# A change to a kernel

A Trainium2 kernel in raw Bass. Each change is traced through the code before it is run; then its result is given, and at the end why.

## The inputs

From the reference program:

~~~python
D_MODEL = 1024
BATCH = 1
SEQ = 1024
DEPTH = 4
DEC_BATCH = 1
DEC_SEQ = 32
PAST_LEN = 512
CHUNK = 64
N_MIXERS = 3
Q_BLOCK = 128
EPS = 1e-6
NEG = -1e30
MIX_W = D_MODEL
MEM_TOKENS = 256
MEM_HEADS = 4
MEM_HEAD_DIM = 64
MEM_W = MEM_HEADS * MEM_HEAD_DIM
BRANCH_W = MIX_W - MEM_W
GATE_W = MIX_W
A_HEADS = 12
A_HEAD_DIM = 64
A_BAND_CHUNKS = 8
A_PAST_ROWS = A_BAND_CHUNKS * CHUNK
A_REL_CLIP = 128
B_HEADS = 6
B_HEAD_DIM = 64
B_V_DIM = 2 * B_HEAD_DIM
C_HEADS = 12
C_NOPE = 64
C_ROPE = 32
C_V = 64
C_Q_LORA = 384
C_KV_LORA = 256
ROPE_BASE = 10000.0
N_A = (DEPTH + 2) // 3
N_B = (DEPTH + 1) // 3
N_C = DEPTH // 3
IN_A = 3 * A_HEADS * A_HEAD_DIM + MEM_W + GATE_W
IN_B = 2 * B_HEADS * 2 * B_HEAD_DIM + B_HEADS * B_V_DIM + MEM_W + GATE_W
IN_C = C_Q_LORA + C_KV_LORA + C_ROPE + MEM_W + GATE_W
kernel_name = "hybrid_chunk_stream_encoder_step"
~~~

The reference program's inputs, by name, type and shape:

~~~text
x_prompt: float32 [1, 1024, 1024]
x_sample: float32 [1, 32, 1024]
cache_a_k: float32 [2, 1, 512, 12, 64]
cache_a_v: float32 [2, 1, 512, 12, 64]
cache_b_k: float32 [1, 1, 512, 6, 2, 64]
cache_b_v: float32 [1, 1, 512, 6, 128]
cache_c_lat: float32 [1, 1, 512, 256]
cache_c_rope: float32 [1, 1, 512, 32]
cache_mem_k: float32 [4, 1, 256, 4, 64]
cache_mem_v: float32 [4, 1, 256, 4, 64]
mem_prompt: float32 [1, 256, 1024]
norm_g: float32 [4, 1024]
final_g: float32 [1024]
mem_norm_g: float32 [4, 1024]
w_mem_kv: float32 [4, 1024, 512]
w_out: float32 [4, 1024, 1024]
w_in_a: float32 [2, 1024, 3584]
rel_bias_a: float32 [2, 257, 12]
w_in_b: float32 [1, 1024, 3584]
lambda_b: float32 [1, 4, 64]
subln_g_b: float32 [1, 128]
w_in_c: float32 [1, 1024, 1952]
q_norm_g_c: float32 [1, 384]
kv_norm_g_c: float32 [1, 256]
w_uq_c: float32 [1, 384, 1152]
w_ukv_c: float32 [1, 256, 1536]
~~~

## The kernel

This version passes the check below. Parts that the changes do not touch are left out, as marked.

~~~python
import math
from contextlib import ExitStack
import numpy as np
import concourse.bass as bass
from concourse import mybir
F32 = mybir.dt.float32
F32R = mybir.dt.float32r
ALU = mybir.AluOpType
ACT = mybir.ActivationFunctionType
D = 1024
KT = D // 128
SEQ, DEC, PAST = 1024, 32, 512
TOK = SEQ + DEC
KEYS = TOK + PAST
MEMT = 256
CHUNK_TOK = TOK // 3
CHUNK_KEY = KEYS // 4
DEPTH, CHUNK = 4, 64
BAND = 640
EPS = 1e-6
NEG = -1e30
Q_LORA, KV_LORA, ROPE = 384, 256, 32
# ... lines 23 to 28 left out
G_NORM, G_FINAL, G_MEM, G_SUB, G_Q, G_KV = 0, 32, 40, 72, 73, 76
N_GAINS = 78
# ... lines 31 to 34 left out
        self.width = segs[-1][1] + segs[-1][2]
# ... lines 36 to 40 left out
        self.job, self.g, self.tiles, self.chunks = job, g, tiles, chunks
# ... lines 42 to 46 left out
        self.n, self.kind, self.layer, self.index, self.tile = n, kind, layer, index, tile
        self.v_turned, self.sides = [], {}
# ... lines 49 to 51 left out
        self.n, self.weight, self.k_tiles, self.what = n, weight, k_tiles, what
        self.a, self.cols, self.dst, self.job = a, cols, dst, job
        self.chunk, self.chunks, self.bank = chunk, chunks, bank
        self.before = None
# ... lines 56 to 73 left out
    both = [b for b in range(spans[0][0], spans[1][1]) if all(x <= b < y for x, y in spans)]
    alone = [[b for b in range(x, y) if b not in both] for x, y in spans]
    column = lambda b, t: 128 * (b - spans[t][0])
    chunks = []
# ... lines 78 to 102 left out
        for at in sorted(x[5] for x in cells):
# ... lines 104 to 110 left out
    kind = job.kind
# ... lines 112 to 137 left out
THIRDS, QUARTERS, KEY_QUARTERS = (token_chunks(TOK, CHUNK_TOK), token_chunks(TOK, TOK // 4),
# ... lines 139 to 146 left out
class Plan:
    def __init__(self):
        self.order = []
        self.weights = []
        self.sides = []
# ... lines 152 to 160 left out
    def phase(self, name, **more):
        more["before"] = dict(turns=self.n_turns, scores=self.n_scores, unit=self.unit_done,
                              side=self.sides[-1] if self.sides else None)
        self.order.append(("phase", self.n_phases, name, more))
        self.n_phases += 1
    def weight(self, source, index, k_tiles, late=False):
        n = len(self.weights)
        self.weights.append((source, index, k_tiles, late))
        return n
# ... lines 170 to 179 left out
        j.before = self.jobs[-1] if self.jobs else None
        j.stored_before = self.stored
        if kind in "AB":
# ... lines 183 to 197 left out
    def side(self, weight, k_tiles, what, a, cols, dst, job, chunk, chunks, bank):
        s = Side(len(self.sides), weight, k_tiles, what, a, cols, dst, job, chunk, chunks, bank)
        s.before, s.unit_before = self.bank_held[bank], self.unit_done
        self.bank_held[bank] = s
        self.sides.append(s)
        return s
    def operand_sides(self, job, bank_of):
        out = []
        for what, kt, chunks in OPERANDS[job.kind]:
            w = job.operand_weights[what]
            job.sides[what] = [self.side(w, kt, what, a, n, None, job, c, len(chunks), bank_of(len(out) + c))
                               for c, (a, n) in enumerate(chunks)]
            out += job.sides[what]
# ... lines 211 to 217 stand in the diff
            self.used(s.weight)
    def scores(self, u, t):
# ... lines 220 to 226 left out
        tile.n, tile.after, tile.at = n, max(found) if found else None, 512 * banks[0]
# ... lines 228 to 234 left out
        u.chunks[c].a, u.chunks[c].p = self.n_turns, self.n_pairs
        self.n_turns += 1
        self.n_pairs += 1
        self.order.append(("turn", u, c))
    def v_turn(self, job, v):
# ... lines 240 to 245 stand in the diff
        self.n_turns += 1
        self.order.append(("bsum", u))
    def stream(self, jobs, late=()):
        order = self.order
# ... lines 250 to 262 left out
        if first.kind in "AB":
# ... lines 264 to 287 left out
        order = self.order
        job, n = u.job, len(u.chunks)
        at = job.units.index(u)
        following = next((j for j in jobs if j.n == job.n + 1), None)
        parts = [[] for _ in range(n)]
# ... lines 293 to 352 left out
        if at == 3 and following is not None and n == 2:
            order.append(("conv", following, 1))
# ... lines 355 to 361 stand in the diff
        x["gates"] = [p.weight("w8", w8 + i, KT) for i in range(8)]
        x["mq"] = [p.weight("w8", w8 + 8 + i, KT) for i in range(2)]
        w8 += 10
# ... lines 365 to 370 left out
        else:
            x["pairs"] = [{what: p.weight("w8", w8 + 3 * i + c, KT) for c, what in enumerate("qkv")}
                          for i in range(6)]
            w8 += 18
# ... lines 375 to 389 stand in the diff
        mixers = [p.job(kind, layer, i, i) for i in range(6)]
        for j, w in zip(memory, x["mq"]):
# ... lines 392 to 406 left out
        if kind == "C":
# ... lines 408 to 417 left out
            p.phase("key_rope")
            for s in p.operand_sides(mixers[0], lambda c: c % 2):
                p.part(s, 0, 1)
# ... lines 421 to 426 stand in the diff
        for f in range(2, KT):
# ... lines 428 to 436 stand in the diff
    def __init__(self, sem):
        self.sem, self.value, self.final, self.values = sem, 0, 0, {}
    def mark(self, *key, by=1):
        self.value += by
        self.values[key] = self.value
        return self.sem
    def upto(self, *key):
        return self.sem, self.values.get(key, 0) if not self.final else self.values[key]
    def all(self):
        return self.sem, self.final
class Counting:
    def __getattr__(self, name):
        return self
    def __call__(self, *args, **more):
# ... lines 451 to 457 stand in the diff
        size = 4 * int(np.prod(free))
        where = place[0] if at is None else at
        if at is None:
            place[0] += -(-size // 32) * 32
        return nc.alloc_sbuf_tensor_at(name, [128, *free], dtype, offset=where)
    h_at = place[0]
    h_flat = sbuf("h_split", [2 * KT * TOK], F32R)
    y_sb = sbuf("y_sb", [KT, TOK])
    w_at = place[0]
    w_raw = sbuf("w_raw", [2, KT * 128])
    w_hi = sbuf("w_hi", [2, KT * 128], F32R)
    w_lo = sbuf("w_lo", [2, KT * 128], F32R)
    qkv_at = place[0]
    q_sp = sbuf("q_split", [2, TOK], F32R)
# ... lines 472 to 479 stand in the diff
    q_raw = sbuf("q_raw", [TOK], at=qo_at)
    b_squares = sbuf("b_squares", [2, 256], at=qo_at + 4 * TOK)
    b_rstd = sbuf("b_rstd", [2, 256], at=qo_at + 4 * TOK + 2048)
# ... lines 483 to 490 left out
    gains = sbuf("gains", [N_GAINS])
    slopes = sbuf("slopes", [6])
    recip = sbuf("recip", [256])
    stat = sbuf("stat", [40])
    small = sbuf("small", [8])
    w_rest = sbuf("w_rest", [6, KT * 128], F32, at=w_at)
# ... lines 497 to 503 stand in the diff
    ko_at = cq_at + 6 * TOK
    ko_v = h_flat[:, ko_at:ko_at + 2 * KEYS].rearrange("p (s t) -> p s t", s=2)
    qe_raw = sbuf("q_even_raw", [TOK], F32, at=h_at + 4 * (ko_at + 2 * KEYS))
# ... lines 507 to 514 left out
        return v_hi[0:rows, block:block + n, :, 0:64], v_lo[0:rows, block:block + n]
    pairs = lambda x: x.rearrange("p (a b) -> p a b", a=2)
# ... lines 517 to 525 stand in the diff
    acc = [ctx.enter_context(nc.psum_tensor(f"acc{i}", [128, 512], F32)) for i in range(2)]
    pair_banks = [s_ps[i // 2][:, 512 * (i % 2):512 * (i % 2) + 512] for i in range(4)] + [t[:, :] for t in t_ps]
    signals = []
    def signal(name):
        signals.append(Signal(ctx.enter_context(nc.semaphore(name))))
# ... lines 531 to 537 stand in the diff
    pair_ready, pair_read = signal("pair_ready"), signal("pair_read")
    operand_hi, operand_lo = signal("operand_hi"), signal("operand_lo")
    vcached_hi, vcached_lo = signal("vcached_hi"), signal("vcached_lo")
    turned, turned_hi, turned_lo = signal("turned"), signal("turned_hi"), signal("turned_lo")
    pv_done, o_gated, o_read = signal("pv_done"), signal("o_gated"), signal("o_read")
# ... lines 543 to 552 left out
    squared, summed, logged, rooted = signal("squared"), signal("summed"), signal("logged"), signal("rooted")
    x_squared, x_added, out_sq_added = signal("x_squared"), signal("x_added"), signal("out_sq_added")
    normed, normed_hi, normed_lo = signal("normed"), signal("normed_hi"), signal("normed_lo")
    normed_stored = [signal(f"normed_stored{i}") for i in range(2)]
    y_hi, y_lo = signal("y_hi"), signal("y_lo")
    x_reloaded = [signal(f"x_reloaded{f}") for f in range(KT)]
    out_ready, out_added, x_stored = signal("out_ready"), signal("out_added"), signal("x_stored")
    memkv_stored, rotated = signal("memkv_stored"), signal("rotated")
    latcache_loaded, rope_loaded, latcache_hi, latcache_lo = (
        signal(n) for n in ("latcache_loaded", "rope_loaded", "latcache_hi", "latcache_lo"))
    keys_roped = signal("keys_roped")
    plan = course()
    out_tile = {w: (m["layer"], f) for t in plan.order if t[0] == "phase" and t[2] == "out"
                for m in (t[3],) for f, w in enumerate(m["weights"])}
    pair_weights = {w: t[3]["layer"] for t in plan.order if t[0] == "phase" and t[2] == "pair"
# ... lines 568 to 578 stand in the diff
        if what == "final":
            return [], D, THIRDS, [(y_sb[:, k, :], G_FINAL + k, None, None, y_out[k * 128:(k + 1) * 128, :])
                                   for k in range(KT)]
        if what == "cq":
            return [c_tmp[:, k, :] for k in range(3)], Q_LORA, THIRDS, [
                (c_tmp[:, k, :], G_Q + k, cq_v[:, 0, k, :], cq_v[:, 1, k, :], None) for k in range(3)]
# ... lines 585 to 593 stand in the diff
            return (slice(0, 256), slice(0, 2 * MEMT)) if part == 0 else (slice(256, TOK), None)
        return (slice(0, 512), slice(0, 512)) if part == 0 else (slice(512, TOK), slice(512, KEYS))
    def splits_of(job, part):
        if job.kind == "C":
            half, quarters = TOK // 2, slice(2 * part, 2 * part + 2)
# ... lines 599 to 606 left out
        if k is not None:
            out.append((raw[1][:, k], k_sp[:, 0, k], k_sp[:, 1, k]))
# ... lines 609 to 617 stand in the diff
        at = 32 + 2 * (u.n % 4) + t
# ... lines 619 to 621 left out
    def sync_program(sp):
# ... lines 623 to 629 stand in the diff
            if name == "wload":
                n = item[1]
                source, index, kt, late = plan.weights[n]
                if late:
                    sp.wait_ge(*operand_lo.upto(plan.last_job[KINDS.index("C")].n, 1))
                if n >= 2:
# ... lines 636 to 661 stand in the diff
                elif what == "latents":
                    sp.wait_ge(*o_read.upto(more["before"]["unit"].n))
                    sp.dma_start(c_cache[:, :, :], lat_cache).then_inc(latcache_loaded.mark("lat", by=16), 16)
                    sp.dma_start(rope_sb[:, :], rope_in).then_inc(rope_loaded.mark("rope", by=16), 16)
                    sp.dma_start(raw[1][64:96, TOK:KEYS], rope_cache).then_inc(rope_loaded.mark("rope", by=16), 16)
                elif what == "key_rope":
                    sp.wait_ge(*rotated.upto("keys", 2))
                    sp.dma_start(rope_out, raw[1][64:96, 0:TOK]).then_inc(k_stored.mark("rope", by=16), 16)
# ... lines 670 to 735 left out
    def scalar_program(act):
# ... lines 737 to 739 left out
        norm_before = None
        def read_side(s):
# ... lines 742 to 754 left out
            if what == "ck":
                act.activation(raw[1][0:64, cols], src[0:64, 0:s.cols], ACT.Copy)
                act.activation(ko_raw[0:64, s.chunk, :], src[64:128, 0:s.cols], ACT.Copy).then_inc(side_read.mark(s.n), 1)
# ... lines 758 to 764 stand in the diff
                dst = c_tmp[:, s.dst, cols]
            elif what in ("mq", "q"):
                dst, scale = q_raw[:, cols], SCALE_64
            else:
                dst = raw[1 if what == "k" else 0][:, cols]
            act.activation(dst, src[:, 0:s.cols], func, scale=scale).then_inc(side_read.mark(s.n), 1)
        def norm(ph, what, layer):
            tiles, width, chunks, steps = norm_plan(what, layer)
            n = sum(c for _, c in chunks)
# ... lines 774 to 780 stand in the diff
                if what == "lat" and k < 2:
                    act.wait_ge(*normed_lo.upto(*norm_before))
                act.activation(raw[k % 2][:, 0:n], tile, ACT.Square).then_inc(squared.mark(ph, k), 1)
            if tiles:
                act.wait_ge(*summed.upto(ph, len(tiles) - 1))
            elif what == "h" and layer == 0:
# ... lines 787 to 802 stand in the diff
                n = item[1]
# ... lines 804 to 809 left out
                act.activation(w_hi[:, n % 2, 0:wide], w_raw[:, n % 2, 0:wide], ACT.Copy).then_inc(whi_made.mark(n), 1)
# ... lines 811 to 819 stand in the diff
                        act.wait_ge(*x_stored.upto(layer - 1, KT - 1))
                    for i in range(6):
                        a, n = THIRDS[i % 3]
                        act.wait_ge(*pair_ready.upto(layer, i))
                        act.activation(y_sb[:, 6 + i // 3, a:a + n], pair_banks[i][:, 0:n], ACT.Silu).then_inc(
                            pair_read.mark(layer, i), 1)
                elif what == "key_rope":
                    act.wait_ge(*normed_stored[0].upto(norm_before[0], 0))
                    act.wait_ge(*normed_stored[1].upto(norm_before[0], 1))
                    act.wait_ge(*normed_lo.upto(*norm_before))
                    act.wait_ge(*keys_roped.upto("lo"))
                elif what == "out":
                    layer = more["layer"]
                    act.wait_ge(*o_read.upto(more["before"]["unit"].n))
                    if more["before"]["unit"].job.kind == "B":
# ... lines 835 to 840 stand in the diff
                _, s, part, parts = item
                if part == parts - 1 and s.what not in ("uqe", "uqo"):
                    read_side(s)
            elif name == "S":
                _, u, t = item
# ... lines 846 to 856 left out
            elif name == "turn":
                _, u, c = item
                chunk = u.chunks[c]
                act.wait_ge(*turned.upto(chunk.a))
                if chunk.p >= 2:
                    act.wait_ge(*pv_done.upto(chunk.p - 2))
                for i, (rows, c0, n) in enumerate(chunk.rects):
                    ins = act.activation(pt[0:rows, chunk.p % 2, 0, c0:c0 + n], t_ps[chunk.a % 2][0:rows, c0:c0 + n], ACT.Copy)
                ins.then_inc(turned_hi.mark(chunk.a), 1)
# ... lines 866 to 871 stand in the diff
                        act.wait_ge(*side_read.upto(job.sides["mq"][-1].n))
                        act.wait_ge(*kcache_loaded.upto(job.n))
                    elif job.kind == "C":
                        act.wait_ge(*side_read.upto(job.sides["ck"][-1].n))
                        act.wait_ge(*side_turned.upto(job.sides["uqo"][-1].n))
                    else:
                        act.wait_ge(*side_read.upto(job.sides["k"][-1].n))
# ... lines 879 to 919 left out
            elif name == "square":
                _, layer, f = item
# ... lines 922 to 926 left out
                if f >= 2:
                    act.wait_ge(*out_sq_added.upto(layer, f - 1))
                act.activation(raw[min(f, 1)][:, 0:TOK], y_sb[:, f, :], ACT.Square).then_inc(squared.mark("out", layer, f), 1)
    def vector_program(dve):
# ... lines 931 to 937 stand in the diff
        dve.wait_ge(*lam_exps.upto(0))
        dve.scalar_tensor_tensor(out=neg_lam, in0=small[:, 6:7], scalar=-LAM_INIT, in1=small[:, 5:6],
                                 op0=ALU.add, op1=ALU.subtract).then_inc(lam_set.mark(0), 1)
        dve.tensor_scalar(sub_gain, gains[:, G_SUB:G_SUB + 1], 1.0 - LAM_INIT, None, ALU.mult).then_inc(lam_set.mark(1), 1)
        dve.wait_ge(*lam_set.upto(1))
        norm_key = None
        last_gate = None
        def rotate(key, x, dst, tmp):
# ... lines 946 to 948 left out
            dve.tensor_tensor(dst[64:96], dst[64:96], tmp[64:96], ALU.add).then_inc(rotated.mark(*key, 2), 1)
        for item in plan.order:
            name = item[0]
            if name == "phase":
                _, ph, what, more = item
                if what == "norm":
# ... lines 955 to 964 stand in the diff
                            dve.wait_ge(*normed_stored[n % 2].upto(ph, n - 2))
# ... lines 966 to 985 stand in the diff
                    dve.wait_ge(*rope_loaded.upto("rope"))
                    dve.tensor_copy(lat_v[:, 0, :, TOK:KEYS], c_cache[:, :, :]).then_inc(latcache_hi.mark(0), 1)
                elif what == "key_rope":
                    dve.wait_ge(*normed_stored[0].upto(norm_key, 0))
                    dve.wait_ge(*normed_stored[1].upto(norm_key, 1))
                    dve.wait_ge(*normed_lo.upto(norm_key, 1))
# ... lines 992 to 995 left out
                            dve.tensor_copy(keys[row:row + 32, 0, :], raw[1][64:96, :]).then_inc(keys_roped.mark("hi", i), 1)
# ... lines 997 to 1002 left out
                        dve.tensor_copy(keys[96:128, 1, :], keys[64:96, 1, :].bitcast(F32)).then_inc(keys_roped.mark("lo"), 1)
# ... lines 1004 to 1017 left out
            elif name == "part":
# ... lines 1019 to 1021 left out
                if s.what in ("uqe", "uqo") and part == parts - 1:
                    half, cols = TOK // 2, slice(s.a, s.a + s.cols)
                    if s.what == "uqe":
                        dst = qe_raw[:, cols]
                    else:
                        dst = qo_raw[:, s.a // half, s.a % half:s.a % half + s.cols]
                    if s.chunk == 0:
                        dve.wait_ge(*operand_lo.upto(s.job.before.n, 1))
# ... lines 1030 to 1035 stand in the diff
                for c, (a, n) in enumerate(THIRDS):
                    x = y_sb[:, f, a:a + n]
                    dve.wait_ge(*out_ready.upto(layer, f, c))
                    dve.tensor_tensor(x, acc[(3 * f + c) % 2][:, 0:n], x, ALU.add).then_inc(out_added.mark(layer, f, c), 1)
# ... lines 1040 to 1139 left out
    def pool_program(pool):
        norm_key = None
        pool.memset(ones[:, :], 1.0)
        pool.memset(eps_sb, EPS).then_inc(ones_set.mark(0), 1)
        for item in plan.order:
            name = item[0]
            if name == "wsplit":
# ... lines 1147 to 1149 left out
                pool.tensor_tensor(w_lo[:, n % 2, 0:wide], w_raw[:, n % 2, 0:wide],
                                   w_hi[:, n % 2, 0:wide].bitcast(F32), ALU.subtract).then_inc(wlo_made.mark(n), 1)
            elif name == "phase":
                _, ph, what, more = item
                if what == "norm":
                    norm_key = ph
# ... lines 1156 to 1170 stand in the diff
                    pool.wait_ge(*operand_hi.upto(job.n, part, i))
                    pool.tensor_tensor(lo, x, hi.bitcast(F32), ALU.subtract).then_inc(operand_lo.mark(job.n, part), 1)
            elif name == "vconv":
                job = item[1]
                pool.wait_ge(*vcached_hi.upto(job.n))
                hi, lo = halves_of_v(job.kind, 128, 8, 4)
                pool.tensor_tensor(lo, cached_v, hi.bitcast(F32), ALU.subtract).then_inc(vcached_lo.mark(job.n), 1)
            elif name == "square":
                _, layer, f = item
# ... lines 1180 to 1183 left out
    def tensor_program(pe):
        pe.wait_ge(*consts_loaded.upto("consts"))
        pe.wait_ge(*ones_set.upto(0))
        norms = {}
# ... lines 1188 to 1197 left out
        def sums(chunks, squares, first, last):
            for c, (a, n) in enumerate(chunks):
                ins = pe.matmul(pair_banks[c][:, 0:n], ones[:, :], squares[:, a:a + n], start=first, stop=last)
            return ins
# ... lines 1202 to 1213 left out
        for item in plan.order:
            name = item[0]
            if name == "phase":
                _, ph, what, more = item
                before = more.get("before")
                if what == "norm":
                    norms[more["what"]] = ph
                    tiles, _, chunks, _ = norm_plan(more["what"], more.get("layer", 0))
                    if tiles and before["scores"]:
                        pe.wait_ge(*scores_biased.upto(before["scores"] - 1, 1))
                    for k in range(len(tiles)):
                        pe.wait_ge(*squared.upto(ph, k))
# ... lines 1226 to 1234 stand in the diff
                elif what == "key_rope":
                    pe.wait_ge(*normed_lo.upto(norms["cq"], 2))
                    pe.wait_ge(*normed_lo.upto(norms["lat"], 1))
# ... lines 1238 to 1246 left out
            elif name == "outtile":
                _, layer, f, w = item
                pe.wait_ge(*wlo_made.upto(w))
                for c, (a, n) in enumerate(THIRDS):
                    i = 3 * f + c
                    if i >= 8:
                        pe.wait_ge(*out_added.upto(layer, (i - 2) // 3, (i - 2) % 3))
                    for k in range(KT):
                        for y, (ws, xs) in enumerate(PASSES):
                            ins = pe.matmul(acc[i % 2][:, 0:n], (w_hi, w_lo)[ws][:, w % 2, 128 * k:128 * k + 128],
# ... lines 1257 to 1280 stand in the diff
            elif name == "S":
                _, u, t = item
# ... lines 1283 to 1392 left out
    half = ROPE // 2
# ... lines 1394 to 1403 left out
def kernel(**inputs):
# ... lines 1405 to 1410 left out
    cols = lambda first: slice(first, first + 128)
    w8 = []
    for layer in range(DEPTH):
        w8 += [_weight_tile(a["w_mem_kv"][layer], cols(128 * t)) for t in range(4)]
    swapped = np.r_[ROPE // 2:ROPE, 0:ROPE // 2]
    for layer, kind in enumerate(KINDS):
# ... lines 1417 to 1437 left out
        x_in=_feature_tiles(np.concatenate([a["x_prompt"][0], a["x_sample"][0]])),
        mem_in=_feature_tiles(a["mem_prompt"][0]),
        w8=np.stack(w8),
# ... lines 1441 to 1454 left out
    outs = dict(y_out=(D, TOK), k_a=(2, 6, 128, PAST + DEC), v_a=(2, 6, 128, PAST + DEC), k_b=(6, 128, TOK),
                v_b=(6, 128, TOK), lat_out=(KV_LORA, TOK), rope_out=(ROPE, TOK), memkv_out=(128, 16, MEMT))
    nc = bacc.Bacc("TRN2", target_bir_lowering=False, num_devices=1, dynamic_dma_scratch_size=1024)
    aps = {}
    for name in list(arrays):
        arrays[name] = np.ascontiguousarray(arrays[name])
        aps[name] = nc.dram_tensor(name, arrays[name].shape, F32, kind="ExternalInput").ap()
# ... lines 1462 to 1467 stand in the diff
    back = lambda x: x.reshape(-1, x.shape[-1]).T
    k_a, v_a = (np.stack([back(r[n][j]) for j in range(2)]) for n in ("k_a", "v_a"))
    k_b, v_b = back(r["k_b"]), back(r["v_b"])
    lat, rope = r["lat_out"].T, r["rope_out"].T
    mem = r["memkv_out"].reshape(128, DEPTH, 2, 2, MEMT).transpose(1, 2, 4, 3, 0).reshape(DEPTH, 2, 1, MEMT, 4, 64)
# ... lines 1473 to 1480 left out
~~~

## The check

Each version is built for the chip and then run in the instruction-level simulator with its race detector on. The run must end, and the outputs must be finite and agree with the reference within bounds. A version can fail by a data race, a semaphore race, a deadlock, NaN or inf, wrong values, a read of memory that it has not written, or a refusal by the build. The simulator fills memory that was never written with NaN and refuses most reads of bytes that still belong to an earlier tile. The race detector takes semaphore waits and drains, with what follows from them, as order. Queue order serves between TensorE's matmuls and transposes, except in the row-tile case below; on another engine it does not order a compute instruction's write after an earlier compute instruction's read, whatever the distance. It also counts as data races, when nothing orders them, two engines on one PSUM bank and 32-partition quadrant, reads included; two matmuls from different row tiles of one tiling mode into one bank and quadrant; and two Pool instructions in which different Q7 cores both read or both write the same 16 partitions, the cores being counted from each operand's start partition. A wait on an engine's compute instruction covers its earlier compute instructions. Most reads of SBUF or PSUM bytes last written under another tensor's name are refused, padding included.

## Change 1, to the kernel above

~~~diff
--- before.py
+++ after.py
@@ -211,7 +211,7 @@
         return out
     def part(self, s, part, parts):
         self.order.append(("part", s, part, parts))
-        if part == parts - 1 and s.chunk == s.chunks - 1:
+        if part == parts - 1 and s.chunk == s.chunks - 1 and s.what != "mem":
             if s.what in ("k", "v"):
                 self.order.append((s.what + "store", s.job))
             self.last_side[s.weight] = s
@@ -240,6 +240,9 @@
         job.v_turned.append(self.n_turns)
         self.n_turns += 1
         self.order.append(("vt", job, v))
+    def memory(self, layer, t):
+        n = len(self.sides)
+        self.part(self.side(None, KT, "mem", 0, MEMT, 4 * layer + t, None, t, 4, n % 2), 0, 1)
     def sum_of_squares(self, u):
         u.sum_turn = self.n_turns
         self.sum_turns[self.n_turns] = u
@@ -355,7 +358,6 @@
 def course():
     p = Plan()
     w8 = 16
-    mem = [p.weight("w8", i, KT) for i in range(16)]
     layers = []
     for layer, kind in enumerate(KINDS):
         x = dict(kind=kind)
@@ -375,15 +377,21 @@
         x["out"] = [p.weight("w8", w8 + i, KT, late=kind == "C" and i < 2) for i in range(KT)]
         w8 += KT
         layers.append(x)
-    p.order += [("wload", 0), ("wload", 1)]
+    p.phase("memload", layer=0)
+    p.phase("xload")
+    p.order += [("wload", 0), ("wload", 1), ("msplit", 0, 0), ("msplit", 0, 1)]
+    p.phase("norm", what="mem")
+    p.order += [("mnorm", 0, k) for k in range(KT)] + [("msplit", 0, 2), ("msplit", 0, 3)]
+    for t in range(2):
+        p.memory(0, t)
     p.split(0)
+    for t in range(2, 4):
+        p.memory(0, t)
+    p.phase("memstore", layer=0)
     p.split(1)
-    p.phase("norm", what="mem")
     p.phase("xsum")
-    for n, w in enumerate(mem):
-        p.part(p.side(w, KT, "mem", 0, MEMT, n, None, 0, 1, n % 2), 0, 1)
-    p.phase("xsummed")
     p.phase("norm", what="h", layer=0)
+    p.order += [("hhi", p.n_phases - 1, k) for k in range(KT)]
     for layer, x in enumerate(layers):
         kind = x["kind"]
         memory = [p.job("M", layer, j, 6 + j) for j in range(2)]
@@ -421,6 +429,8 @@
             p.stream(mixers, x["out"][:2])
         else:
             p.stream(memory + mixers)
+        if layer < DEPTH - 1:
+            p.phase("memload", layer=layer + 1)
         p.phase("out", layer=layer, weights=x["out"])
         p.used(*x["out"][:2])
         p.order += [("square", layer, 0), ("square", layer, 1)]
@@ -428,9 +438,21 @@
             p.order.append(("outtile", layer, f, x["out"][f]))
             p.used(x["out"][f])
             p.order.append(("square", layer, f))
-        p.order.append(("outsum", layer))
+            if f < 6 and layer < DEPTH - 1:
+                k = 2 * (f - 2)
+                p.order += [("msplit", layer + 1, f - 2), ("mnorm", layer + 1, k), ("mnorm", layer + 1, k + 1)]
+        p.order.append(("outsum", layer, 0))
+        if layer < DEPTH - 1:
+            p.memory(layer + 1, 0)
+        p.order.append(("outsum", layer, 1))
         if layer < DEPTH - 1:
             p.phase("norm", what="h", layer=layer + 1)
+            ph = p.n_phases - 1
+            for t in range(1, 4):
+                p.memory(layer + 1, t)
+                p.order.append(("hhi", ph, t - 1))
+            p.phase("memstore", layer=layer + 1)
+            p.order += [("hhi", ph, k) for k in range(3, KT)]
     p.phase("norm", what="final", layer=DEPTH)
     return p
 class Signal:
@@ -451,7 +473,7 @@
         return self
 def encoder(nc, x_in, mem_in, w8, wc_q, wc_kv, gains_in, lambda_in, rel_in, kcache, vcache, lat_cache,
             rope_cache, memk_cache, memv_cache, ident_in, dist_in, cmask_in, rope_in, slope_in,
-            y_out, k_a, v_a, k_b, v_b, lat_out, rope_out, memkv_out, x_scr):
+            y_out, k_a, v_a, k_b, v_b, lat_out, rope_out, memkv_out, x_scr, rstd_scr):
     ctx = ExitStack()
     place = [-(-nc.sbuf_base // 64) * 64]
     def sbuf(name, free, dtype=F32, at=None):
@@ -472,8 +494,17 @@
     k_sp = sbuf("k_split", [2, KEYS], F32R)
     v_flat = sbuf("v_split", [3 * 13 * 128], F32R)
     c_tmp = sbuf("c_latents", [6, TOK], F32, at=qkv_at)
+    mw_raw = sbuf("mw_raw", [4, KT * 128], F32, at=qkv_at)
+    mw_lo = sbuf("mw_lo", [4, KT * 128], F32R, at=qkv_at)
+    mw_hi = sbuf("mw_hi", [4, KT * 128], F32R, at=qkv_at + 16 * KT * 128)
+    mem_kv = sbuf("mem_kv", [4, MEMT], F32, at=qkv_at + 32 * KT * 128)
+    mem_rstd = sbuf("mem_rstd", [MEMT], F32, at=qkv_at + 32 * KT * 128 + 16 * MEMT)
+    assert qkv_at + 32 * KT * 128 + 20 * MEMT <= place[0]
     raw = [sbuf("raw0", [KEYS]), sbuf("raw1", [KEYS])]
     c_cache = sbuf("c_cache", [2, PAST], at=place[0])
+    mem_x = sbuf("mem_x", [KT, MEMT], F32, at=place[0])
+    mem_lo = sbuf("mem_lo", [KT, MEMT], F32R, at=place[0])
+    mem_hi = sbuf("mem_hi", [KT, MEMT], F32R, at=place[0] + 4 * KT * MEMT)
     prob = sbuf("prob", [PROB])
     qo_at = place[0]
     qo_sp = sbuf("q_odd_split", [2, TOK], F32R)
@@ -497,7 +528,6 @@
     assert place[0] <= nc.sbuf_usable_end, place[0]
     neg_lam, eps_sb, sub_gain = small[:, 0:1], small[:, 1:2], small[:, 2:3]
     h_v = h_flat[:, :].rearrange("p (s k t) -> p s k t", s=2, k=KT)
-    memh_v = h_flat[:, :].rearrange("p (s f) -> p s f", s=2)
     lat_v = h_flat[:, 0:4 * KEYS].rearrange("p (s k t) -> p s k t", s=2, k=2)
     cq_at = 4 * KEYS
     cq_v = h_flat[:, cq_at:cq_at + 6 * TOK].rearrange("p (s k t) -> p s k t", s=2, k=3)
@@ -517,9 +547,6 @@
     rope_v = pairs(rope_sb[:, :])
     qo_raw = w_rest[:, 4:6, Q_LORA:Q_LORA + TOK // 2]
     ko_raw = w_rest[:, 0:4, Q_LORA:Q_LORA + CHUNK_KEY]
-    y_flat = y_sb[:, :, :].rearrange("p k t -> p (k t)")
-    mem_x = y_flat[:, 0:KT * MEMT].rearrange("p (k t) -> p k t", k=KT)
-    mem_kv = prob[:, 0:16 * MEMT].rearrange("p (n t) -> p n t", n=16)
     rstd = rstd_sb[:, :]
     s_ps = [ctx.enter_context(nc.psum_tensor(f"scores{i}", [128, 1024], F32)) for i in range(2)]
     t_ps = [ctx.enter_context(nc.psum_tensor(f"turned{i}", [128, 512], F32)) for i in range(2)]
@@ -531,7 +558,10 @@
         return signals[-1]
     consts_loaded = signal("consts_loaded")
     ones_set, lam_dots, lam_exps, lam_set = (signal(n) for n in ("ones_set", "lam_dots", "lam_exps", "lam_set"))
-    mem_loaded, x_tail_loaded, x_head_loaded = (signal(n) for n in ("mem_loaded", "x_tail_loaded", "x_head_loaded"))
+    mem_loaded, rstd_stored = signal("mem_loaded"), signal("rstd_stored")
+    mw_loaded = [signal(f"mw_loaded{i}") for i in range(4)]
+    mw_hi_made, mw_lo_made = signal("mw_hi_made"), signal("mw_lo_made")
+    mem_normed, mem_hi_made, mem_lo_made = signal("mem_normed"), signal("mem_hi_made"), signal("mem_lo_made")
     w_loaded = [signal(f"w_loaded{i}") for i in range(2)]
     whi_made, wlo_made = signal("whi_made"), signal("wlo_made")
     side_ready, side_read, side_turned = signal("side_ready"), signal("side_read"), signal("side_turned")
@@ -568,11 +598,7 @@
                     for w in t[3]["weights"]}
     def norm_plan(what, layer):
         if what == "mem":
-            steps = [(mem_x[:, k, :], G_MEM + 8 * i + k,
-                      memh_v[:, 0, (8 * i + k) * MEMT:(8 * i + k + 1) * MEMT],
-                      memh_v[:, 1, (8 * i + k) * MEMT:(8 * i + k + 1) * MEMT], None)
-                     for i in range(DEPTH) for k in range(KT)]
-            return [mem_x[:, k, :] for k in range(KT)], D, [(0, MEMT)], steps
+            return [mem_x[:, k, :] for k in range(KT)], D, [(0, MEMT)], []
         if what == "h":
             return [], D, THIRDS, [(y_sb[:, k, :], G_NORM + 8 * layer + k, h_v[:, 0, k, :], h_v[:, 1, k, :], None)
                                    for k in range(KT)]
@@ -585,9 +611,7 @@
         return [c_tmp[:, 3 + k, :] for k in range(2)], KV_LORA, THIRDS, [
             (c_tmp[:, 3 + k, :], G_KV + k, lat_v[:, 0, k, 0:TOK], lat_v[:, 1, k, 0:TOK],
              lat_out[k * 128:(k + 1) * 128, :]) for k in range(2)]
-    def norm_slot(what, n):
-        if what == "mem":
-            return raw[n % 2][:, MEMT * (n // 2 % 4):MEMT * (n // 2 % 4) + MEMT], 8
+    def norm_slot(n):
         return raw[n % 2][:, 0:TOK], 2
     def key_parts(job, part):
         if job.kind == "M":
@@ -609,9 +633,13 @@
         return out
     def moving(s):
         if s.what == "mem":
-            return lambda x, k: memh_v[:, x, (8 * (s.dst // 4) + k) * MEMT:(8 * (s.dst // 4) + k + 1) * MEMT]
+            return lambda x, k: (mem_hi, mem_lo)[x][:, k, :]
         src = cq_v if s.what in ("uqe", "uqo") else lat_v if s.what in ("ck", "cv") else h_v
         return lambda x, k: src[:, x, k, s.a:s.a + s.cols]
+    def stationary(s):
+        if s.what == "mem":
+            return mw_hi[:, s.dst % 4, :], mw_lo[:, s.dst % 4, :]
+        return w_hi[:, s.weight % 2, :], w_lo[:, s.weight % 2, :]
     def stat_at(u, t):
         return 4 * (u.n % 2) + 2 * t
     def sum_square(u, t):
@@ -623,7 +651,6 @@
         for dst, src in ((ident[:, :], ident_in), (gains[:, :], gains_in), (slopes[:, :], slope_in),
                          (lam[:, :], lambda_in.partition_broadcast(128))):
             sp.dma_start(dst, src).then_inc(consts_loaded.mark("consts", by=16), 16)
-        sp.dma_start(mem_x, mem_in).then_inc(mem_loaded.mark("mem", by=16), 16)
         norm_key = None
         for item in plan.order:
             name = item[0]
@@ -636,26 +663,38 @@
                     sp.wait_ge(*wlo_made.upto(n - 2))
                 src = dict(w8=w8, wc_q=wc_q, wc_kv=wc_kv)[source][index]
                 sp.dma_start(w_raw[:, n % 2, 0:128 * kt], src).then_inc(w_loaded[n % 2].mark(n, by=16), 16)
-                if n == 1:
-                    sp.dma_start(y_sb[:, 2:KT, :], x_in[:, 2:KT, :]).then_inc(x_tail_loaded.mark("x", by=16), 16)
             elif name == "phase":
                 _, ph, what, more = item
                 if what == "norm":
                     norm_key = ph
+                    if more["what"] == "mem":
+                        sp.wait_ge(*rooted.upto(ph))
+                        sp.dma_start(rstd_scr, mem_rstd[:, :]).then_inc(rstd_stored.mark("mem", by=16), 16)
                     for n, step in enumerate(norm_plan(more["what"], more.get("layer", 0))[3]):
                         if step[4] is not None:
                             sp.wait_ge(*normed.upto(ph, n))
                             sp.dma_start(step[4], raw[n % 2][:, 0:TOK]).then_inc(
                                 normed_stored[n % 2].mark(ph, n, by=16), 16)
-                elif what == "xsum":
-                    sp.wait_ge(*normed.upto(norm_key, 31))
-                    sp.dma_start(y_sb[:, 0:2, :], x_in[:, 0:2, :]).then_inc(x_head_loaded.mark("x", by=16), 16)
-                elif what == "xsummed":
-                    sp.wait_ge(*side_read.upto(15))
-                    sp.dma_start(memkv_out, mem_kv).then_inc(memkv_stored.mark("mem", by=16), 16)
+                elif what == "memload":
+                    layer = more["layer"]
+                    if layer:
+                        sp.wait_ge(*pv_done.upto(more["before"]["unit"].chunks[-1].p))
+                        sp.wait_ge(*rstd_stored.upto("mem"))
+                        sp.dma_start(mem_rstd[:, :], rstd_scr).then_inc(mem_loaded.mark("rstd", layer, by=16), 16)
+                    sp.dma_start(mem_x[:, :, :], mem_in).then_inc(mem_loaded.mark(layer, by=16), 16)
+                    for t in range(4):
+                        sp.dma_start(mw_raw[:, t, :], w8[4 * layer + t]).then_inc(mw_loaded[t].mark(layer, by=16), 16)
+                elif what == "xload":
+                    for f in range(KT):
+                        sp.dma_start(y_sb[:, f, :], x_in[:, f, :]).then_inc(x_reloaded[f].mark("x", by=16), 16)
+                elif what == "memstore":
+                    layer = more["layer"]
+                    sp.wait_ge(*side_read.upto(more["before"]["side"].n))
+                    sp.dma_start(memkv_out[:, 4 * layer:4 * layer + 4, :], mem_kv[:, :, :]).then_inc(
+                        memkv_stored.mark(layer, by=16), 16)
                 elif what == "operands":
                     sp.wait_ge(*normed_lo.upto(norm_key, KT - 1))
-                    sp.wait_ge(*memkv_stored.upto("mem"))
+                    sp.wait_ge(*memkv_stored.upto(more["layer"]))
                     wide = 1024 if more["kind"] == "C" else MEMT
                     sp.dma_start(bias[:, 0:wide], cmask_in[:, 0:wide]).then_inc(
                         bias_loaded.mark("mask", more["layer"], by=16), 16)
@@ -758,7 +797,7 @@
                 return
             func, scale = ACT.Copy, 1.0
             if what == "mem":
-                dst = mem_kv[:, s.dst, :]
+                dst = mem_kv[:, s.dst % 4, :]
             elif what == "gate":
                 dst, func = y_sb[:, s.dst, cols], ACT.Silu
             elif what == "latent":
@@ -774,7 +813,7 @@
             if norm_before is not None and tiles:
                 act.wait_ge(*normed_lo.upto(*norm_before))
             if what == "mem":
-                act.wait_ge(*mem_loaded.upto("mem"))
+                act.wait_ge(*mem_loaded.upto(0))
             for k, tile in enumerate(tiles):
                 if k >= 2:
                     act.wait_ge(*summed.upto(ph, k - 2))
@@ -787,16 +826,17 @@
                 act.wait_ge(*summed.upto("x"))
             else:
                 act.wait_ge(*summed.upto("out", layer - 1))
+            root = mem_rstd[:, :] if what == "mem" else rstd
             for c, (a, cols) in enumerate(chunks):
-                act.activation(rstd[:, a:a + cols], pair_banks[c][:, 0:cols], ACT.Ln, scale=1.0 / width,
+                act.activation(root[:, a:a + cols], pair_banks[c][:, 0:cols], ACT.Ln, scale=1.0 / width,
                                bias=eps_sb).then_inc(logged.mark(ph, c), 1)
             act.wait_ge(*logged.upto(ph, len(chunks) - 1))
-            act.activation(rstd[:, 0:n], rstd[:, 0:n], ACT.Exp, scale=-0.5).then_inc(rooted.mark(ph), 1)
+            act.activation(root[:, 0:n], root[:, 0:n], ACT.Exp, scale=-0.5).then_inc(rooted.mark(ph), 1)
             for i, step in enumerate(steps):
-                if step[2] is not None:
+                if what != "h" and step[2] is not None:
                     act.wait_ge(*normed.upto(ph, i))
-                    act.activation(step[2], norm_slot(what, i)[0], ACT.Copy).then_inc(normed_hi.mark(ph, i), 1)
-            return ph, len(steps) - 1
+                    act.activation(step[2], norm_slot(i)[0], ACT.Copy).then_inc(normed_hi.mark(ph, i), 1)
+            return (ph, len(steps) - 1) if steps else norm_before
         for item in plan.order:
             name = item[0]
             if name == "wsplit":
@@ -811,9 +851,17 @@
             elif name == "phase":
                 _, ph, what, more = item
                 if what == "norm":
+                    if more["what"] == "h":
+                        h_steps = norm_plan("h", more["layer"])[3]
                     norm_before = norm(ph, more["what"], more.get("layer", 0))
                     if more["what"] == "final":
                         norm_before = None
+                elif what == "xsum":
+                    for f in range(KT):
+                        act.wait_ge(*x_reloaded[f].upto("x"))
+                        if f >= 2:
+                            act.wait_ge(*x_added.upto(f - 1))
+                        act.activation(raw[min(f, 1)][:, 0:TOK], y_sb[:, f, :], ACT.Square).then_inc(x_squared.mark(f), 1)
                 elif what == "pair":
                     layer = more["layer"]
                     if layer:
@@ -835,6 +883,18 @@
                         act.wait_ge(*b_normed.upto(more["before"]["unit"].n))
                     for k in range(KT):
                         act.activation(h_v[:, 0, k, :], y_sb[:, k, :], ACT.Copy).then_inc(y_hi.mark(layer, k), 1)
+            elif name == "msplit":
+                _, layer, t = item
+                act.wait_ge(*mw_loaded[t].upto(layer))
+                act.activation(mw_hi[:, t, :], mw_raw[:, t, :], ACT.Copy).then_inc(mw_hi_made.mark(layer, t), 1)
+            elif name == "mnorm":
+                _, layer, k = item
+                act.wait_ge(*mem_normed.upto(layer, k))
+                act.activation(mem_hi[:, k, :], mem_x[:, k, :], ACT.Copy).then_inc(mem_hi_made.mark(layer, k), 1)
+            elif name == "hhi":
+                _, ph, k = item
+                act.wait_ge(*normed.upto(ph, k))
+                act.activation(h_steps[k][2], norm_slot(k)[0], ACT.Copy).then_inc(normed_hi.mark(ph, k), 1)
             elif name == "exp_table":
                 act.preload_act_table_set("natural_log_exp_and_others")
             elif name == "part":
@@ -866,6 +926,9 @@
             elif name == "conv":
                 _, job, part = item
                 if part == 0:
+                    if job.kind == "M" and job.index == 0:
+                        act.wait_ge(*memkv_stored.upto(job.layer))
+                        act.wait_ge(*rstd_stored.upto("mem"))
                     if job.before is not None:
                         act.wait_ge(*scores_ready.upto(job.before.units[-1].tiles[0].n))
                     if job.kind == "M":
@@ -931,7 +994,7 @@
         dve.wait_ge(*consts_loaded.upto("consts"))
         dve.wait_ge(*ones_set.upto(0))
         for i in range(2):
-            dve.tensor_tensor_reduce(out=prob[:, 64 * i:64 * i + 64],
+            dve.tensor_tensor_reduce(out=prob[:, 4096 + 64 * i:4160 + 64 * i],
                                      in0=lam[:, 128 * i:128 * i + 64], in1=lam[:, 128 * i + 64:128 * i + 128],
                                      scale=1.0, scalar=0.0, op0=ALU.mult, op1=ALU.add,
                                      accum_out=small[:, 3 + i:4 + i]).then_inc(lam_dots.mark(i), 1)
@@ -955,10 +1018,13 @@
                     norm_key = ph
                     kind = more["what"]
                     _, _, _, steps = norm_plan(kind, more.get("layer", 0))
-                    dve.wait_ge(*rooted.upto(ph))
+                    if steps:
+                        dve.wait_ge(*rooted.upto(ph))
+                    else:
+                        mem_key = ph
                     for n, (tile, g, hi, _, store) in enumerate(steps):
                         w = tile.shape[-1]
-                        slot, slots = norm_slot(kind, n)
+                        slot, slots = norm_slot(n)
                         if n >= slots and hi is not None:
                             dve.wait_ge(*normed_lo.upto(ph, n - slots))
                         if n >= 2 and store is not None:
@@ -966,20 +1032,10 @@
                         dve.scalar_tensor_tensor(out=slot, in0=tile, scalar=gains[:, g:g + 1], in1=rstd[:, 0:w],
                                                  op0=ALU.mult, op1=ALU.mult).then_inc(normed.mark(ph, n), 1)
                 elif what == "xsum":
-                    dve.wait_ge(*normed_lo.upto(norm_key, 31))
-                    for n, f in enumerate([2, 3, 4, 5, 6, 7, 0, 1]):
-                        if n == 0:
-                            dve.wait_ge(*x_tail_loaded.upto("x"))
-                        if n == 6:
-                            dve.wait_ge(*x_head_loaded.upto("x"))
-                        if n >= 2:
-                            dve.wait_ge(*x_added.upto(n - 1))
-                        dve.tensor_tensor(raw[min(n, 1)][:, 0:TOK], y_sb[:, f, :], y_sb[:, f, :],
-                                          ALU.mult).then_inc(x_squared.mark(n), 1)
-                        if n:
-                            dve.wait_ge(*x_squared.upto(n))
-                            dve.tensor_tensor(raw[0][:, 0:TOK], raw[0][:, 0:TOK], raw[1][:, 0:TOK],
-                                              ALU.add).then_inc(x_added.mark(n), 1)
+                    for f in range(1, KT - 1):
+                        dve.wait_ge(*x_squared.upto(f))
+                        dve.tensor_tensor(raw[0][:, 0:TOK], raw[0][:, 0:TOK], raw[1][:, 0:TOK],
+                                          ALU.add).then_inc(x_added.mark(f), 1)
                 elif what == "latent_cache":
                     dve.wait_ge(*side_read.upto(more["before"]["side"].n))
                     dve.wait_ge(*latcache_loaded.upto("lat"))
@@ -1030,6 +1086,14 @@
                     dve.wait_ge(*side_ready.upto(s.n))
                     dve.scalar_tensor_tensor(out=dst, in0=acc[s.bank][:, 0:s.cols], scalar=SCALE_C, in1=rope_sb[:, cols],
                                              op0=ALU.mult, op1=ALU.mult).then_inc(side_turned.mark(s.n), 1)
+            elif name == "mnorm":
+                _, layer, k = item
+                g = G_MEM + 8 * layer + k
+                dve.wait_ge(*rooted.upto(mem_key))
+                dve.wait_ge(*mem_loaded.upto(layer))
+                dve.scalar_tensor_tensor(out=mem_x[:, k, :], in0=mem_x[:, k, :], scalar=gains[:, g:g + 1],
+                                         in1=mem_rstd[:, :], op0=ALU.mult, op1=ALU.mult).then_inc(
+                    mem_normed.mark(layer, k), 1)
             elif name == "outtile":
                 _, layer, f, _ = item
                 dve.wait_ge(*x_reloaded[f].upto(layer))
@@ -1156,15 +1220,26 @@
                     for n, (_, _, hi, lo, _) in enumerate(norm_plan(more["what"], more.get("layer", 0))[3]):
                         if hi is not None:
                             pool.wait_ge(*normed_hi.upto(ph, n))
-                            pool.tensor_tensor(lo, norm_slot(more["what"], n)[0], hi.bitcast(F32),
+                            pool.tensor_tensor(lo, norm_slot(n)[0], hi.bitcast(F32),
                                                ALU.subtract).then_inc(normed_lo.mark(ph, n), 1)
                 elif what == "operands" and more["kind"] == "C":
                     pool.wait_ge(*normed_hi.upto(norm_key, KT - 1))
+                    pool.wait_ge(*memkv_stored.upto(more["layer"]))
                     pool.memset(v_hi[:, :, :, 64:128].bitcast(F32), 1.0).then_inc(ones_set.mark("values"), 1)
                 elif what == "latent_cache":
                     pool.wait_ge(*latcache_hi.upto(0))
                     pool.tensor_tensor(lat_v[:, 1, :, TOK:KEYS], c_cache[:, :, :], lat_v[:, 0, :, TOK:KEYS].bitcast(F32),
                                        ALU.subtract).then_inc(latcache_lo.mark(0), 1)
+            elif name == "msplit":
+                _, layer, t = item
+                pool.wait_ge(*mw_hi_made.upto(layer, t))
+                pool.tensor_tensor(mw_lo[:, t, :], mw_raw[:, t, :], mw_hi[:, t, :].bitcast(F32),
+                                   ALU.subtract).then_inc(mw_lo_made.mark(layer, t), 1)
+            elif name == "mnorm":
+                _, layer, k = item
+                pool.wait_ge(*mem_hi_made.upto(layer, k))
+                pool.tensor_tensor(mem_lo[:, k, :], mem_x[:, k, :], mem_hi[:, k, :].bitcast(F32),
+                                   ALU.subtract).then_inc(mem_lo_made.mark(layer, k), 1)
             elif name == "conv":
                 _, job, part = item
                 for i, (x, hi, lo) in enumerate(splits_of(job, part)):
@@ -1226,9 +1301,11 @@
                         if more["what"] == "lat" and k == 0:
                             pe.wait_ge(*rooted.upto(norms["cq"]))
                         sums(chunks, raw[k % 2], k == 0, k == len(tiles) - 1).then_inc(summed.mark(ph, k), 1)
-                elif what == "xsummed":
-                    pe.wait_ge(*x_added.upto(7))
-                    sums(THIRDS, raw[0], True, True).then_inc(summed.mark("x"), 1)
+                elif what == "xsum":
+                    pe.wait_ge(*x_added.upto(KT - 2))
+                    sums(THIRDS, raw[0], True, False)
+                    pe.wait_ge(*x_squared.upto(KT - 1))
+                    sums(THIRDS, raw[1], False, True).then_inc(summed.mark("x"), 1)
                 elif what == "pair":
                     layer = more["layer"]
                     pair(more["weights"], h_v, normed_lo, norms["h"], lambda i, c: pair_ready.mark(layer, 3 * i + c))
@@ -1257,24 +1334,27 @@
                                             h_v[:, xs, k, a:a + n], start=k == 0 and y == 0, stop=k == KT - 1 and y == 2)
                     ins.then_inc(out_ready.mark(layer, f, c), 1)
             elif name == "outsum":
-                layer = item[1]
-                pe.wait_ge(*out_sq_added.upto(layer, 6))
-                sums(THIRDS, raw[0], True, False)
-                pe.wait_ge(*squared.upto("out", layer, 7))
-                sums(THIRDS, raw[1], False, True).then_inc(summed.mark("out", layer), 1)
+                _, layer, half = item
+                if half == 0:
+                    pe.wait_ge(*out_sq_added.upto(layer, 6))
+                    sums(THIRDS, raw[0], True, False)
+                else:
+                    pe.wait_ge(*squared.upto("out", layer, 7))
+                    sums(THIRDS, raw[1], False, True).then_inc(summed.mark("out", layer), 1)
             elif name == "part":
                 _, s, part, parts = item
-                x, w = moving(s), s.weight % 2
+                x, w = moving(s), stationary(s)
                 products = [(k, y) for k in range(s.k_tiles) for y in range(3)]
                 if part == 0:
-                    if s.chunk == 0:
+                    if s.what == "mem":
+                        pe.wait_ge(*mw_lo_made.upto(s.dst // 4, s.dst % 4))
+                        pe.wait_ge(*mem_lo_made.upto(s.dst // 4, KT - 1))
+                    elif s.chunk == 0:
                         pe.wait_ge(*wlo_made.upto(s.weight))
-                    if s.what == "mem" and s.dst % 4 == 0:
-                        pe.wait_ge(*normed_lo.upto(norms["mem"], 2 * s.dst + 7))
                     held_free(s.before)
                 for k, y in products[len(products) * part // parts:len(products) * (part + 1) // parts]:
                     ws, xs = PASSES[y]
-                    ins = pe.matmul(acc[s.bank][:, 0:s.cols], (w_hi, w_lo)[ws][:, w, 128 * k:128 * k + 128], x(xs, k),
+                    ins = pe.matmul(acc[s.bank][:, 0:s.cols], w[ws][:, 128 * k:128 * k + 128], x(xs, k),
                                     start=k == 0 and y == 0, stop=k == s.k_tiles - 1 and y == 2)
                 if part == parts - 1:
                     ins.then_inc(side_ready.mark(s.n), 1)
@@ -1462,6 +1542,7 @@
     for name, shape in outs.items():
         aps[name] = nc.dram_tensor(name, shape, F32, kind="ExternalOutput").ap()
     aps["x_scr"] = [nc.dram_tensor(f"x_scr{i}", (128, KT, TOK), F32, kind="Internal").ap() for i in range(DEPTH - 1)]
+    aps["rstd_scr"] = nc.dram_tensor("rstd_scr", (128, MEMT), F32, kind="Internal").ap()
     encoder(nc, **aps)
     r = run_bass_kernel_spmd(nc, [arrays], core_ids=[0]).results[0]
     y = r["y_out"].T
~~~

### Trace

**Step 1. The hunks in order.**
- `part`: "mem" sides skip the k/v store and `used` bookkeeping.
- `memory(layer, t)`: a side with weight None, dst `4*layer+t`, bank `n % 2` of `acc`.
- `course`: memory work moves from one block at the start to four tiles per layer, adding `memload`, `xload`, `msplit`, `mnorm`, `memstore` and `hhi`. `outsum` splits in two, with `p.memory(layer + 1, 0)` between the halves.
- Buffers: `mw_raw`/`mw_lo`, `mw_hi`, `mem_kv`, `mem_rstd` over q/k/v; `mem_x`/`mem_lo`, `mem_hi` over `prob`; DRAM `rstd_scr`.
- Signals: `mw_loaded[0..3]`, `mw_hi_made`, `mw_lo_made`, `mem_normed`, `mem_hi_made`, `mem_lo_made`, `rstd_stored`.
- `norm_plan("mem")` has no steps; `norm_slot(n)` drops the mem case; `moving`/`stationary` select the mem operands.
- SP: x loads per tile, memory loads and stores per layer, rstd saved and reloaded.
- ACT: x squares, splits, `root`, `hhi`, waits at the first M conversion. DVE: `prob` scratch moved to 4096, x adds, `mnorm`. Pool: lows, extra memset wait. PE: xsum in two parts, mem waits, split `outsum`.

**Step 2. Space.** `q_sp` has 8448 bytes, `k_sp` 12544, `v_flat` 19968, 40960 together. `mw_raw` covers 0..16384, `mw_hi` 16384..32768, `mem_kv` 32768..36864, `mem_rstd` up to 37888. The new assert holds. `mem_x` and `mem_hi` take 16384 bytes from the start of `prob`, which the old `mem_kv` view of 16*256 floats also used. The lambda products now need 4224 floats of `prob`. PROB is in a left-out line, so this bound cannot be formed. The products start at byte 16384, clear of `mem_hi`.

**Step 3. Names.** PE reads `mem_lo` and `mw_lo`, which Pool writes under those names. Pool reads `mem_x`, last written by DVE under `mem_x`, and `mw_raw`, written by DMA. The next layer reloads both raw names before reading them. `mem_rstd` is written by ACT in layer 0 and by DMA from `rstd_scr` later. The reads have proper writers.

**Step 4. Layer 0 memory norm.** ACT waits `mem_loaded.upto(0)` = 16, squares into `raw[k % 2]` and waits `summed(k-2)`. `Ln` and `Exp` go to `mem_rstd`. DVE `mnorm` waits `rooted`, hence after every square's read of `mem_x`, and overwrites `mem_x[k]`. ACT makes hi after `mem_normed`, Pool lo after `mem_hi_made`. PE waits `mem_lo_made(0, 7)`. Sides 0..3 use banks 0, 1, 0, 1; sides 2 and 3 have sides 0 and 1 as `before`. No gap shows here.

**Step 5. x sum.** ACT f=0 writes raw0, f=1 raw1. DVE f=1 waits `x_squared(1)` and adds. ACT f=2 waits `x_added(1)` before reusing raw1. DVE f=2 waits `x_squared(2)`, which follows `x_added(1)`, so its own raw0 write is ordered through a semaphore too. f=6 is the last add; ACT f=7 waits `x_added(6)`. PE sums raw0 after `x_added(6)` and raw1 after `x_squared(7)`. Bank 0's earlier `Ln` read is in front of those squares on ACT. All eight squares are counted once.

**Step 6. Loads for a later layer.** SP waits `pv_done` of the last chunk, which covers earlier PE reads of q, k, v and the turned probabilities, then `rstd_stored`. `mem_loaded` goes 16, 32 (rstd), 48 (x) for layer 1; DVE waits 48, so both transfers have landed. Each `mw_loaded[t]` has one transfer in flight. ACT `msplit` follows `mw_loaded`, hence `pv_done`, before writing over v bytes.

**Step 7. Reuse of q/k/v afterwards.** ACT waits `memkv_stored(layer)` and `rstd_stored` at the first M conversion; the C memset waits `memkv_stored`. `c_tmp` covers bytes 0..25344, clear of `mem_kv`, and its writer waits a `side_ready` that covers earlier PE reads of the mw tiles. Several v writers are in left-out lines; nothing printed shows an unordered one.

**Step 8. `hhi` and deadlock.** DVE step n waits `normed_lo(n-2)`, Pool waits `normed_hi(n)`, ACT issues hi 0 after reading side t=1. Does that side need anything from the h norm? PE waits only `mw_lo_made`, `mem_lo_made` and the bank, all made earlier in each engine's order. ACT proceeds, then 0, 1, 2, and 3..7 after the store. There is no cycle.

**Step 9. Bank of the first memory side after `out`.** Out tiles write `acc[i % 2]`, i = 3f+c. At f=7, i=21, 22, 23 use banks 1, 0, 1. DVE reads them with `dve.tensor_tensor(x, acc[(3 * f + c) % 2][:, 0:n], x, ALU.add)` and marks `out_added(layer, 7, c)`. PE for i=22 waits `out_added(6, 2)`, for i=23 `out_added(7, 0)`. Then the order has `outsum 0`, `memory(layer+1, 0)`, `outsum 1`. Does PE know that i=22 or i=23 has been read before the side's `start` matmul overwrites 256 columns of that bank?

- `outsum 0` waits `out_sq_added(layer, 6)`. That rests on squares 0..6, so on tiles up to f=6.
- The side waits `mw_lo_made(layer+1, 0)`, whose msplit stands behind f=2.
- It waits `mem_lo_made(layer+1, 7)`. `k = 2 * (f - 2)` gives k=6, 7 at f=5, so DVE makes `mem_normed(7)` before it starts on outtile 6.
- `held_free(s.before)` gets `bank_held[bank]`. The printed part of `course` from `phase("out")` to `outsum` never sets `bank_held`, and `outtile` creates no side. The holder is something older than the out phase. The body of `held_free` is left out, but its argument names no out tile.
- `squared("out", layer, 7)`, which rests on f=7's adds, is waited only in `outsum 1`, after the side.

With bank 0, `out_added(7, 1)` is missing; with bank 1, `out_added(7, 2)`. The parity of n does not rescue it. The earlier form reached `acc` again only after waits on the h norm, which followed `outsum` and square 7.

**Step 10. What that is.** PE writes an `acc` bank while the DVE read of the last out tile there is unordered. The Trainium skill's PSUM page says that TensorE and VectorE on one bank and quadrant at once is a collision, and asks for a guard by bank. It is also a write after read on the same bytes. TensorE queue order covers only PE's two writes. Sides t=1..3 come after `outsum 1`, whose wait on square 7 covers f=7.

**Step 11. The split sum itself.** `outsum 0` opens groups in `pair_banks[0..2]` and the side uses `acc`, so those accumulations are undisturbed.

**Step 12. Forecast.** Step 9 holds at the first layer boundary, whatever the timing, since the detector goes by order. Wrong values might follow on some schedules, but the race is met first. Uncertainty remains in the unseen `held_free` and PROB. The expected failure is a data race on an `acc` bank between the first memory side's matmul and the DVE add of out tile 7.

Verdict before the run: it fails with a data race (chance of passing: 13 in 100).

### Result

The version failed with a data race.

~~~text
PsumBankConflict: PSUM bank conflict (core 0): PE WRITE(acc0) and the earlier DVE READ(acc0) both use PSUM bank 6, partitions 0-31, and nothing orders them: the earlier instruction is DVE instruction #827 and engine PE is only synchronized with DVE instructions through #826.
Prior Instruction I-7316 : DVE TensorTensor wait:S[out_ready]>=23 out=[dt.float32@y_sb_50_set+7744:[[8448, 128], [1, 352]]] in=[dt.float32@acc0_set:[[512, 128], [1, 352]], dt.float32@y_sb_50_set+7744:[[8448, 128], [1, 352]]] op=AluOpType.add  update:S[out_added]++1
Current Instruction I-17485 :  PE Matmult wait:S[o_read]>=40 out=[dt.float32@acc0_set:[[512, 128], [1, 256]]] in=[dt.float32r@mem_hi_68_set:[[2048, 128], [1, 256]], dt.float32r@mw_hi_60_set:[[4096, 128], [1, 128]]] start_tensor_calc=True stop_tensor_calc=False tile_size=(128, 128) tile_position=(0, 0) 
~~~

## Trying a fix

Step 9 of the trace found this fault. `out_ready` 23 is layer 0's i=22, so f=7, c=1 in `acc0`; DVE #827 is that add, and `out_added(0, 7, 1)` is the wait that side 4, the 256-column PE write, lacks.

~~~diff
--- before.py
+++ after.py
@@ -1350,4 +1350,6 @@
                         pe.wait_ge(*mw_lo_made.upto(s.dst // 4, s.dst % 4))
                         pe.wait_ge(*mem_lo_made.upto(s.dst // 4, KT - 1))
+                        if s.dst >= 4 and s.dst % 4 == 0:
+                            pe.wait_ge(*out_added.upto(s.dst // 4 - 1, KT - 1, 1 + s.bank))
                     elif s.chunk == 0:
                         pe.wait_ge(*wlo_made.upto(s.weight))
~~~

For bank 0 the wait names i=22, for bank 1 i=23, so PE writes only after the last DVE read of that bank, whatever the parity of n. Those adds need nothing from the side, so no cycle arises. Sides 1 to 3 follow `outsum 1`. The space is unchanged. The risk is a later fault at the reused q/k/v or `prob` bytes, where left-out lines decide. Chance of passing: 66 in 100.

The patched version passed the check.

The run confirms that the missing wait on the last adds was the fault, and shows no second one; the patched version was not run on a chip. The patch cures the fault and orders no more than that bank needs. The first try's "side 4" holds as `dst` 4, not as `s.n`: `operand_sides` creates layer 0 sides in between. No other printed place needs mending.

## Why change 1 failed

The deciding rule comes from the check: two engines on one PSUM bank and quadrant need an order, whatever columns they touch. The PSUM page of the Trainium skill states the same for the chip: a collision error, with colliding reads mostly wrong. An unordered matmul may also replace the sums before the add reads them, so a chip is exposed too. Before the change, the whole `outsum`, with its wait on square 7 and so on every add, stood on PE before the next write of `acc`.

The trace in hindsight. Step 9 decided it, and the first result settles its open parity for the side reported: `acc0`. The body of `held_free` was left out; the message's `o_read` wait supports the guess that the holder predates the out phase. PROB's bound in step 2 and the v writers in step 7 rested on left-out lines; the patched version keeps those lines and the check accepts them.

To carry over. When a matmul is moved to a place where another engine may still be using its PSUM bank, list the waits in front of it on PE, with what follows from them, and check that they cover every other engine's last access to that bank and quadrant.
